# A change to a kernel

A Trainium2 kernel in Tile. Each change is traced through the code before it is run; then its result is given, and at the end why.

## The inputs

From the reference program:

~~~python
D_MODEL = 1024
BATCH = 1
SEQ = 512
DEPTH = 2
EXPAND = 2
D_MIX = EXPAND * D_MODEL
D_CONV = D_MIX // 2
D_RET = D_MIX - D_CONV
CONV_GROUPS = 8
CONV_K = 3
RET_HEADS = 8
RET_HEAD_DIM = D_RET // RET_HEADS
CHUNK = 128
ROPE_BASE = 10000.0
NORM_EPS = 1e-6
IN_COLS = 4 * D_CONV + 4 * D_RET
N_META = 16
EPS = 1e-6
SSD_D_INNER = 2 * D_MODEL
SSD_HEAD_DIM = 64
SSD_HEADS = SSD_D_INNER // SSD_HEAD_DIM
SSD_GROUPS = 8
SSD_HPG = SSD_HEADS // SSD_GROUPS
SSD_STATE = 128
SSD_CONV = 4
SSD_CHUNK = 128
SSD_CONV_DIM = SSD_D_INNER + 2 * SSD_GROUPS * SSD_STATE
SSD_IN_DIM = SSD_D_INNER + SSD_CONV_DIM + SSD_HEADS
MLA_HEADS = 16
MLA_NOPE = 64
MLA_ROPE = 32
MLA_V = 64
MLA_QK = MLA_NOPE + MLA_ROPE
MLA_Q_RANK = 384
MLA_KV_RANK = 256
MLA_IN_DIM = MLA_Q_RANK + MLA_KV_RANK + MLA_ROPE
ROPE_THETA = 10000.0
ATTN_BLOCK = 128
D_FF = 4 * D_MODEL
N_SSD_LAYERS = (DEPTH + 1) // 2
N_MLA_LAYERS = DEPTH // 2
_drawn_inputs = setup_inputs
def setup_inputs(seed=0):
    out = dict(first_inputs(seed))
    for name, value in second_inputs(seed + 1).items():
        if name != "x":
            out[name + "_2"] = value
    return out
def setup_inputs(seed=0):
    import zlib
    import numpy as np
    out = dict(_drawn_inputs(seed))
    spreads = {}
    factors = {'ln_mix_2': 3.541,
     'ln_mlp_2': 3.41,
     'ssd_conv_b_2': 3.505,
     'ssd_norm_2': 5.149,
     'mla_q_a_norm_2': 8.0,
     'mla_kv_a_norm_2': 8.0,
     'mla_q_norm_2': 8.0,
     'mla_k_norm_2': 8.0,
     'ssd_d_2': 4.262}
    for name, (base, spread) in spreads.items():
        noise = np.random.default_rng([zlib.crc32(name.encode()), seed]).standard_normal(out[name].shape)
        drawn = base * np.exp(spread * noise) if base else spread * noise
        out[name] = __import__('jax').numpy.asarray(drawn.astype(out[name].dtype))
    for name, factor in factors.items():
        out[name] = (out[name] * factor).astype(out[name].dtype)
    return out
~~~

## The kernel

This version passes the check below. Parts that the changes do not touch are left out, as marked.

~~~python
import math
from contextlib import ExitStack
import numpy as np
import concourse.bass as bass
import concourse.tile as tile
from concourse import mybir
F32 = mybir.dt.float32
F32R = mybir.dt.float32r
I32 = mybir.dt.int32
BF16 = mybir.dt.bfloat16
AF = mybir.ActivationFunctionType
ALU = mybir.AluOpType
PSUM = bass.MemoryType.PSUM
P = 128
D = 1024
SEQ = 512
META = 16
T2 = SEQ + META
HW = T2 // 2
EPS = 1e-6
RET_HEADS = 8
CAST = 2
# ... lines 23 to 25 left out
class Stream:
# ... lines 27 to 29 left out
        self.plan = []
        self.done = []
        self.pos = 0
    def add(self, key, loads, kt, cols, perm=None, rcols=None, eng=None):
        self.plan.append((key, loads, kt, cols, perm, rcols or cols, eng or self.nc.vector))
    def emit(self, i):
        if i < len(self.done):
            return
        nc = self.nc
        key, loads, kt, cols, perm, rcols, eng = self.plan[i]
        hi = self.pool.tile([P, 2048], F32R, tag="whi", name=f"whi{i}", bufs=2)
        lo = self.pool.tile([P, 2048], F32R, tag="wlo", name=f"wlo{i}", bufs=2)
        raw = self.pool.tile([P, 2048], F32, tag="wraw", name=f"wraw{i}", bufs=2)
# ... lines 43 to 65 stand in the diff
        while len(self.done) <= min(i + 1, len(self.plan) - 1):
            self.emit(len(self.done))
        self.pos += 1
        r = self.done[i]
        self.done[i] = None
        return r
def build(ctx, tc, a, stop=None):
    nc = tc.nc
    V = nc.vector
    out = a["out"]
    cp = ctx.enter_context(tc.tile_pool(name="cp", bufs=1))
    wp = ctx.enter_context(tc.tile_pool(name="wp", bufs=2))
# ... lines 78 to 80 left out
    ws = Stream(tc, wp)
    for l in range(2):
        w_in, w_out = a["w_in"][l], a["w_out"][l]
        for p in range(4):
            for nm, b0 in (("c", 1024), ("x", 2048), ("b", 0), ("z", 3072)):
                c0 = b0 + 256 * p
                ws.add((l, nm, p), [(0, w_in[:, c0 : c0 + 256])], 8, 256)
        for q in range(4):
            ws.add((l, "oa", q), [(0, w_out[:1024, 256 * q : 256 * q + 256])], 8, 256)
        for p in range(4):
            for nm, b0 in (("q", 4096), ("k", 5120), ("v", 6144), ("rz", 7168)):
                c0 = b0 + 256 * p
                ws.add((l, nm, p), [(0, w_in[:, c0 : c0 + 256])], 8, 256)
        for q in range(4):
            ws.add((l, "ob", q), [(0, w_out[1024:, 256 * q : 256 * q + 256])], 8, 256)
    sw_in, sw_out = a["ssd_w_in_2"][0], a["ssd_w_out_2"][0]
# ... lines 97 to 103 stand in the diff
        if g == 4:
            for q in range(4):
                ws.add(("so", 0, q), [(0, sw_out[:1024, 256 * q : 256 * q + 256])], 8, 256)
    for q in range(4):
        ws.add(("so", 1, q), [(0, sw_out[1024:1792, 256 * q : 256 * q + 256])], 6, 256)
    ws.add(("so", 2, 0), [(0, sw_out[1792:])], 2, 1024)
    def plan_mlp(i):
        up, dn = a["mlp_w_up_2"][i], a["mlp_w_down_2"][i]
        for f in range(4):
            for q in range(4):
                c0 = 1024 * f + 256 * q
# ... lines 115 to 118 left out
    mw_in, mw_q, mw_kv, mw_out = (a[n][0] for n in ("mla_w_in_2", "mla_w_q_b_2", "mla_w_kv_b_2", "mla_w_out_2"))
    for q in range(2):
        ws.add(("mi", q), [(0, mw_in[:, 256 * q : 256 * q + 256])], 8, 256)
    def perm_i(d, r):
        hv = [(d[:, :, 0:128], r[:, :, 0:128])]
# ... lines 124 to 128 left out
    def perm_q(d, r):
# ... lines 130 to 134 left out
        r = r.rearrange("p k (h c) -> p k h c", h=4)
        return [(d[:, :, 256 * i : 256 * i + 256].rearrange("p k (h c) -> p k h c", h=4),
                 r[:, :, :, 64 * i : 64 * i + 64]) for i in range(2)]
# ... lines 138 to 146 stand in the diff
    pairs = pair_ctx.enter_context(tc.tile_pool(name="pairs", bufs=1, space=PSUM))
    PB = [pairs.tile([P, 2, 512], F32, name=f"pb{i}") for i in range(2)]
    BANK = [PB[i // 2][:, i % 2] for i in range(4)] + side
    turn = [0, 0]
    def acc():
        turn[0] += 1
        return BANK[(turn[0] - 1) % 4]
    def acc2():
        turn[1] += 1
        return PB[(turn[1] - 1) % 2]
    ident = cp.tile([P, P], F32, name="ident")
    nc.scalar.dma_start(ident, a["c_ident"])
    ones = cp.tile([P, P], F32, name="ones")
# ... lines 160 to 162 left out
    tri = cp.tile([P, P], F32, name="tri")
    cols = cp.tile([P, 4], F32, name="cols")
    Rx = cp.tile([P, T2], F32, name="Rx")
    vec = cp.tile([P, 3 * P], F32, name="vec")
    xres = cp.tile([P, 8, T2], F32, name="xres")
    V_PRE, V_POST, V_CW, V_LNM, V_LNF = 0, 16, 32, 80, 96
    V_SCW, V_SCB, V_SNG, V_QA, V_KVA = 128, 256, 288, 304, 307
    class Operand:
        def __init__(self, name):
            self.t = [[xp.tile([P, 4, T2], F32R, tag=f"x{q}{i}", name=f"x{q}{i}_{name}") for i in range(2)]
                      for q in "hl"]
        def __call__(self, q, k, cs):
            return self.t[q][k // 4][:, k % 4, cs]
    def gcol(base, i):
        return vec[:, base + i : base + i + 1]
    def prep(X, k, cs, g, src=None):
        src = xres[:, k, cs] if src is None else src
        nc.scalar.activation(X(0, k, cs), src, AF.Identity, scale=g)
        V.scalar_tensor_tensor(X(1, k, cs), src, g, X(0, k, cs).bitcast(F32), ALU.mult, ALU.subtract)
    def mm3(outs, w, wsl, x, nk):
        for k in range(nk):
            for wq, xq in ((0, 0), (0, 1), (1, 0)):
                for ps, cs in outs:
                    nc.tensor.matmul(ps, w[wq][:, k, wsl], x(xq, k, cs), start=(k == 0 and wq + xq == 0),
                                     stop=(k == nk - 1 and wq == 1))
# ... lines 188 to 192 left out
    def mixop(mix):
        return lambda q, k, cs: mix[k][q][:, cs]
    def rsqrt_small(y, m, t):
        V.tensor_scalar(y.bitcast(I32), m.bitcast(I32), -0.5, 1597463007.0, ALU.mult, ALU.add)
        for _ in range(3):
# ... lines 198 to 204 left out
    def split(dst, src, cs, eng=V):
# ... lines 206 to 208 left out
    def sq_acc(mk, dst, k, src, name):
        if k == 0:
            nc.scalar.activation(dst, src, AF.Square)
        else:
            v = mk(name)[:, : src.shape[-1]]
            nc.scalar.activation(v, src, AF.Square)
            nc.gpsimd.tensor_tensor(dst, dst, v, ALU.add)
    def rstd(dst, sums, n, bank):
        ps = bank[:, : sums.shape[-1]]
        nc.tensor.matmul(ps, ones, sums, start=True, stop=True)
        rsqrt_mean(dst, ps, n)
    def rsqrt_mean(dst, ps, n):
        nc.scalar.activation(dst, ps, AF.Sqrt, bias=eps, scale=1.0 / n)
        V.reciprocal(dst, dst)
    def halves(t):
        return t.rearrange("p (h c) -> p h c", h=2)
    CS = QS = slice(META, T2)
    HS = (slice(0, HW), slice(HW, T2))
    PARTS = ((0, 256), (256, 512))
    FULL = ((0, 512),)
    MS = slice(0, SEQ)
# ... lines 230 to 241 stand in the diff
        sums = bp.tile([P, SEQ], F32, name="sums1")
        oS = bp.tile([P, 8, SEQ], F32, name="oS")
        rot = tc.dram_tile([2, P, SEQ], F32, name="rot")
        xraw = oS.rearrange("p k s -> p (k s)").rearrange("p (b d) -> p b d", b=4)
# ... lines 246 to 278 stand in the diff
                    ("ssd_conv_w_2", "o t (k p) -> (o t k) p", 128, 0), ("ssd_conv_b_2", "o (k p) -> (o k) p", 32, 1),
                    ("ssd_norm_2", "o (k p) -> (o k) p", 16, 1), ("mla_q_a_norm_2", "o (k p) -> (o k) p", 3, 1),
                    ("mla_kv_a_norm_2", "o (k p) -> (o k) p", 2, 1)):
# ... lines 282 to 287 stand in the diff
            mt = bp.tile([P, 4, 256], F32, tag="v", name="mt", bufs=2).rearrange("p a b -> p (a b)")
            nc.sync.dma_start(mt[:META], a["meta_tokens_2"])
            for k in range(8):
                nc.tensor.transpose(D1[:, META * k : META * k + META],
                                    mt[:META, P * k : P * k + P], ident[:META, :META])
            V.tensor_copy(xres[:, :, :META], D1[:, : 8 * META].rearrange("p (k t) -> p k t", k=8))
            msq = tmp("msq")
            V.tensor_tensor(msq[:, : 8 * META].rearrange("p (k t) -> p k t", k=8), xres[:, :, :META],
                            xres[:, :, :META], ALU.mult)
            V.tensor_reduce(msq[:, 256 : 256 + META], msq[:, : 8 * META].rearrange("p (k t) -> p t k", k=8),
# ... lines 298 to 304 stand in the diff
            V.tensor_scalar(ang, ang, cols[:, 0:1], None, ALU.mult)
            m12 = oS[:, 2]
# ... lines 307 to 309 left out
            m22 = oS[:, 3]
# ... lines 311 to 315 left out
            first = True
            for m, big in ((m12, 4096.0), (m22, 4194304.0)):
# ... lines 318 to 328 left out
                first = False
# ... lines 330 to 352 left out
        def dense(key, x, off=META):
            w = ws.next(key)
            res = []
            for n in range(2):
                ps = acc()
# ... lines 358 to 366 stand in the diff
                        ps = acc()[:, :256]
# ... lines 368 to 381 stand in the diff
                    for n, ps in dense((l, "c", p), X):
                        V.tensor_tensor(cR[n], ps, RR, ALU.mult)
                    for n, ps in dense((l, "x", p), X):
# ... lines 385 to 423 left out
            for p in range(4):
# ... lines 425 to 436 left out
                for b in range(0, 4, 2):
                    pss = [acc()[:, :256] for _ in range(2)]
                    for i in range(2):
                        t0 = META + P * (b + i)
# ... lines 441 to 444 left out
                for n, ps in dense((l, "rz", p), X):
                    s = tmp(f"rs{l}{p}{n}")
                    V.tensor_tensor(s, ps, R, ALU.mult)
                    nc.scalar.activation(s, s, AF.Silu)
                    sz.append(s)
                ss = bp.tile([P, 24], F32, tag="ss", name=f"ss{l}{p}", bufs=2)
# ... lines 451 to 477 stand in the diff
                    on = tmp(f"on{l}{h}")
                    for i in range(4):
                        nc.scalar.activation(on[:, P * i : P * i + P], op[:, P * i : P * i + P], AF.Identity,
                                             scale=ss[:, 8 + 4 * n + i : 9 + 4 * n + i])
                    tp = (C0, C1)[n]
                    for i in range(4):
                        nc.tensor.transpose(tp[:, P * i : P * i + P], on[:, P * i : P * i + P], ident)
# ... lines 485 to 488 left out
            Xn = Operand(f"n{l + 1}")
# ... lines 490 to 493 left out
            def residual(i, o0, o1):
                rp = tmp(f"rp{l}{o0}")[:, : o1 - o0]
                rsqrt_mean(rp, (C0, C1)[i][:, :256], D)
                xs = slice(META + o0, META + o1)
                sp_ = (D0, D1)[i][:, :256]
                for k in range(8):
                    eng = V if k % 2 == 0 else nc.gpsimd
                    eng.tensor_tensor(oS[:, k, o0:o1], oS[:, k, o0:o1], rp, ALU.mult)
                for k in range(8):
                    V.scalar_tensor_tensor(xres[:, k, xs], oS[:, k, o0:o1], gcol(V_POST, 8 * l + k),
                                           xres[:, k, xs], ALU.mult, ALU.add)
                    prep(Xn, k, xs, gcol(gbase, k))
                    sq = sqt(f"sqx{l}{k}{o0}")[:, :256]
# ... lines 507 to 512 stand in the diff
                    V.tensor_tensor(oS[:, k], ps, oS[:, k], ALU.add)
# ... lines 514 to 524 stand in the diff
                if u == 1:
                    residual(i, os_.start, os_.stop)
            X = Xn
# ... lines 528 to 538 stand in the diff
            rstd(dst[:, HS[i]], sm[:, HS[i]], n, banks[i])
    with ExitStack() as c2:
        sp = c2.enter_context(tc.tile_pool(name="sp", bufs=1))
        def tmp(name, tag="u", bufs=3):
            return sp.tile([P, T2], F32, tag=tag, name=name, bufs=bufs)
        CH = [(0, META)] + [(META + P * c, P) for c in range(4)]
        small = {n: sp.tile([P, 5, 32], F32, name=n) for n in ("dt", "acs", "wd", "cdec")}
        dt, acs, wd, cdec = (small[n] for n in ("dt", "acs", "wd", "cdec"))
        acsD = tc.dram_tile([32, T2], F32, name="acsD")
        dcol = sp.tile([P, 16], F32, name="dcol")
        for i in range(2):
# ... lines 550 to 555 stand in the diff
        nc.gpsimd.dma_start(ea, a["ssd_a_log_2"].partition_broadcast(P))
        nc.scalar.activation(ea, ea, AF.Exp)
        def conv_silu(ps, j, tag, name):
            u = tmp(f"u{name}")
            V.tensor_tensor(halves(u), ps, halves(Rx), ALU.mult)
            t = sp.tile([P, T2], F32, tag=tag, name=name, bufs=2)
            wc = [gcol(V_SCW, 32 * q + j) for q in range(4)]
            nc.scalar.activation(t, u, AF.Identity, scale=wc[3], bias=gcol(V_SCB, j))
            for q in (2, 1, 0):
                d = 3 - q
                V.scalar_tensor_tensor(t[:, d:], u[:, : T2 - d], wc[q], t[:, d:], ALU.mult, ALU.add)
            nc.scalar.activation(u, t, AF.Tanh)
# ... lines 568 to 578 stand in the diff
            f = [tmp(f"sf{i}", "sz", 3)[:, :160] for i in range(3)] + [tmp("sf3", "rb", 1)[:, :160]]
            x_, e_, s_, q_ = f
            V.memset(x_[:, :32], 0.0)
            V.tensor_copy(x_[:META, :32], D0[:META, :32])
            V.tensor_copy(x_[:, 32:], D0[:, 32:160])
            V.scalar_tensor_tensor(e_, x_, -1.0, x_, ALU.mult, ALU.max)
            nc.scalar.activation(e_, e_, AF.Exp, scale=-1.0)
            V.tensor_scalar(s_, e_, 2.0, None, ALU.add)
            V.reciprocal(s_, s_)
            V.tensor_tensor(s_, s_, e_, ALU.mult)
            V.tensor_tensor(e_, s_, s_, ALU.mult)
            V.tensor_scalar(q_, e_, 1.0 / 17.0, None, ALU.mult)
            for n in range(15, 1, -2):
                V.scalar_tensor_tensor(q_, q_, 1.0 / n, e_, ALU.add, ALU.mult)
            V.scalar_tensor_tensor(q_, q_, 1.0, s_, ALU.add, ALU.mult)
            V.tensor_scalar(x_, x_, 0.0, None, ALU.max)
            dtf = dt.rearrange("p c h -> p (c h)")
            V.scalar_tensor_tensor(dtf, q_, 2.0, x_, ALU.mult, ALU.add)
            V.tensor_scalar(dt[:, 0], dt[:, 0], cols[:, 2:3], None, ALU.mult)
            V.scalar_tensor_tensor(e_.rearrange("p (c h) -> p c h", c=5), dt, -1.0,
                                   ea.unsqueeze(1).to_broadcast([P, 5, 32]), ALU.mult, ALU.mult)
            cs_ps = D0
            nc.tensor.matmul(cs_ps[:, :160], tri, e_, start=True, stop=True)
            nc.tensor.matmul(cs_ps[:, 160:320], ones, e_, start=True, stop=True)
            acf, wdf, cdf = (t.rearrange("p c h -> p (c h)") for t in (acs, wd, cdec))
            V.tensor_copy(acf, cs_ps[:, :160])
            V.tensor_tensor(wdf, cs_ps[:, 160:320], acf, ALU.subtract)
            nc.scalar.activation(wdf, wdf, AF.Exp)
            V.tensor_tensor(wdf, wdf, dtf, ALU.mult)
            nc.scalar.activation(cdf, cs_ps[:, 160:320], AF.Exp)
            aT = tmp("aT")[:32]
            for c, (t0, W) in enumerate(CH):
                tp = (D0, D1)[c % 2][:32, :W]
                nc.tensor.transpose(tp, acs[:W, c, :], ident[:W, :W])
                V.tensor_copy(aT[:, t0 : t0 + W], tp)
            nc.gpsimd.dma_start(acsD, aT)
        mix = []
        def out_pass(i, mix):
# ... lines 617 to 623 stand in the diff
                ps = dense2(w, k if last else k % 2, mixop(mix), len(mix))
                xk = halves(xres[:, k])
                V.tensor_tensor(xk, ps, xk, ALU.add)
                if last:
                    prep(Xn, k, slice(0, T2), gcol(V_LNF, k))
# ... lines 629 to 638 stand in the diff
            w = ws.next(("sz", g))
            sz = []
            for n in range(2):
                t = tmp(f"sz{g}{n}", "sz", 3)
                ps = dense2(w, n, X, 8)
                u = tmp(f"zu{g}{n}")
                V.tensor_tensor(halves(u), ps, halves(Rx), ALU.mult)
                nc.scalar.activation(t, u, AF.Tanh, scale=0.5)
                V.scalar_tensor_tensor(t, t, 1.0, u, ALU.add, ALU.mult)
                sz.append(t)
            if g == 4:
                out_pass(0, mix)
                mix = []
# ... lines 652 to 657 stand in the diff
                if c in (0, 3):
                    y0 = t0
                    y = [C0, C1]
                ab = sp.tile([P, 4, P], F32, tag="ab", name=f"ab{nm}", bufs=3)
                nc.gpsimd.dma_start(ab[:, :, :W], acsD[hs, ts_].partition_broadcast(P))
                ctr = D0
                nc.tensor.matmul(ctr[:W, :W], Bs[:, ts_], Cs[:, ts_], start=True, stop=True)
# ... lines 665 to 670 left out
                M = sp.tile([P, 4, P], F32, tag="M", name=f"M{nm}", bufs=2)
# ... lines 672 to 674 left out
                nc.scalar.activation(M[:W, :, :W], M[:W, :, :W], AF.Exp, scale=-1.0)
                V.tensor_tensor(M[:W, :, :W], M[:W, :, :W], cb[:W, :W].unsqueeze(1).to_broadcast([W, 4, W]), ALU.mult)
                xd = sp.tile([P, 4, 64], F32, tag="xd", name=f"xd{nm}", bufs=2)
                xt = ctr[:W, P : 3 * P].rearrange("p (h e) -> p h e", h=4)
                V.tensor_tensor(xd[:W], xt, dt[:W, c, hs].unsqueeze(2).to_broadcast([W, 4, 64]), ALU.mult)
                if c > 0:
                    eb = sp.tile([P, 4, P], F32, tag="eb", name=f"eb{nm}", bufs=2)
# ... lines 682 to 693 stand in the diff
                    Bt = sp.tile([P, P], F32, tag="Bt", name=f"Bt{nm}", bufs=2)
                    nc.scalar.copy(Bt[:W], ctr[:W, 3 * P :])
                    st = D1
                    nc.tensor.matmul(st[:, :256], Bt[:W], xw[:W].rearrange("p h e -> p (h e)"), start=True, stop=True)
                    stv = st[:, :256].rearrange("p (h e) -> p h e", h=4)
                    nx = sp.tile([P, 4, 64], F32, tag="prev", name=f"pv{nm}", bufs=2)
# ... lines 700 to 704 left out
                    prev = nx
                if c in (2, 4):
                    ys = slice(y0, t0 + W)
                    for n in range(2):
                        V.scalar_tensor_tensor(gz[n][:, ys], xs[n][:, ys], dcol[:, 2 * g + n : 2 * g + n + 1],
                                               y[n][:, : t0 + W - y0], ALU.mult, ALU.add)
                        nc.gpsimd.tensor_tensor(gz[n][:, ys], gz[n][:, ys], sz[n][:, ys], ALU.mult)
# ... lines 712 to 731 stand in the diff
                nc.gpsimd.dma_start(d2, rs)
                nc.gpsimd.dma_start(rb, d2.rearrange("a b -> (a b)").partition_broadcast(P))
# ... lines 734 to 740 stand in the diff
                for i in range(2):
                    nc.scalar.activation(rb[:, HS[i]], bs[i][:, :HW], AF.Sqrt, bias=eps, scale=1.0 / 1024.0)
                    V.reciprocal(rb[:, HS[i]], rb[:, HS[i]])
            if g == 7:
                out_pass(1, mix)
                mix = []
# ... lines 747 to 751 left out
        Xn, sums = out_pass(2, mix)
        X = Xn
# ... lines 754 to 789 left out
    with ExitStack() as c3:
        mp = c3.enter_context(tc.tile_pool(name="mp", bufs=1))
        R2 = mp.tile([P, T2], F32, name="R2")
        V.tensor_tensor(R2, Rx, Rx, ALU.mult)
        sums = mp.tile([P, T2], F32, name="sums2")
        def tmp(name):
            return mp.tile([P, T2], F32, tag="r", name=name, bufs=3)
# ... lines 797 to 825 left out
        X = Xn
# ... lines 827 to 830 left out
    with c4:
        ap = c4.enter_context(tc.tile_pool(name="ap", bufs=1))
        def tmp(name, tag="tmp", bufs=4):
            return ap.tile([P, T2], F32, tag=tag, name=name, bufs=bufs)
# ... lines 835 to 857 left out
        ps = mdense(5)
# ... lines 859 to 867 left out
        mains = ctx.enter_context(tc.tile_pool(name="mains", bufs=1, space=PSUM))
        BANK[:4] = [mains.tile([P, 512], F32, name=f"main{i}") for i in range(4)]
        cyc = {"acc": [0, BANK[0:2]], "pt": [0, BANK[2:4]], "S": [0, BANK[4:7]]}
        def bank(kind):
            c = cyc[kind]
            c[0] += 1
            return c[1][(c[0] - 1) % len(c[1])]
# ... lines 875 to 882 left out
        tp = side[2]
        for j, c0 in enumerate(KC):
# ... lines 885 to 905 left out
        kS, kP, kR, kT, kU = (kn[:, i] for i in range(5))
# ... lines 907 to 914 left out
        def project(b):
# ... lines 916 to 933 left out
            row = ap.tile([P, SEQ], F32, tag="row", name=f"krow{b}", bufs=2)
# ... lines 935 to 956 left out
            for c in range(5):
                c0 = 0 if c == 0 else META + P * (c - 1)
# ... lines 959 to 973 left out
            row = ap.tile([P, SEQ], F32, tag="row", name=f"qrow{b}", bufs=2)
            nc.scalar.copy(row, rp)
            tp = bank("acc")
# ... lines 977 to 982 left out
            V.tensor_tensor(rm, tp.rearrange("p (i h c) -> p i h c", i=4, c=32)[:, :, :, 0],
                            Rl[:, 9:13].unsqueeze(2).to_broadcast([P, 4, 4]), ALU.mult)
            V.tensor_scalar(fl(rm), fl(rm), 1.0 / 96.0, EPS, ALU.mult, ALU.add)
            rsqrt_small(fl(rq), fl(rm), fl(rt_))
            V.tensor_tensor(rq, rq, Rl[:, 0:4].unsqueeze(2).to_broadcast([P, 4, 4]), ALU.mult)
            return Qh, Kh, v, rq
        mix = []
        def attend(b, Qh, Kh, v, rq):
            for hp in range(2):
                op = BANK[7]
                for i in range(4):
                    L = META + P * (i + 1)
                    n = P * (i + 1)
                    cs_ = [(0, L)] if L <= 512 else [(0, HW), (HW, T2)]
                    pts = []
                    for e in range(2):
                        h = 2 * hp + e
                        nm = f"{b}{h}{i}"
                        st = ap.tile([P, 8], F32, tag="st", name=f"st{nm}", bufs=4)
                        r_ = rq[:, i, h : h + 1]
                        sps = []
                        for j, (c0, c1_) in enumerate(cs_):
                            sp_ = bank("S")[:, : c1_ - c0]
# ... lines 1006 to 1021 left out
                        pt = ap.tile([P, 5 * P], F32, tag="pT", name=f"pT{nm}", bufs=3)
# ... lines 1023 to 1033 left out
                    for c in range(i + 2):
                        for e in range(2):
# ... lines 1036 to 1040 left out
                            else:
                                nc.tensor.matmul(o, v[:META, 0, 64 * h : 64 * h + 64], pts[e][:META, n : n + P],
                                                 start=False, stop=True)
# ... lines 1044 to 1066 stand in the diff
            dump(nc, a, xres, ident, BANK, xp)
            return
    with ExitStack() as c5:
        mp = c5.enter_context(tc.tile_pool(name="mq", bufs=1))
        R2 = mp.tile([P, SEQ], F32, name="R2b")
        V.tensor_tensor(R2, Rx[:, QS], Rx[:, QS], ALU.mult)
        rt = mp.tile([P, 4, D], F32, name="rt")
        for f in range(4):
            mix = []
            for q in range(4):
                w = ws.next(("up", 1, f, q))
                for n in range(2):
                    nm = f"{f}{q}{n}"
# ... lines 1080 to 1089 left out
            if f == 0:
                for b in range(4):
                    for hh in range(2):
                        tp = BANK[4 + hh]
# ... lines 1094 to 1124 left out
def constants():
    f = np.float32
    inv = np.array(INV_FREQ, np.uint32).view(f)
    cols = np.zeros((P, 4), f)
# ... lines 1129 to 1144 left out
            gsel[(r1, r2, r2, r1)[blk], P + p] = (1.0, 1.0, -1.0, 1.0)[blk]
            gsel[(r1, r2)[blk % 2], 2 * P + p] = 1.0
    rinv = f(1.0) / (f(10000.0) ** (np.arange(0, 32, 2, dtype=f) / f(32.0)))
# ... lines 1148 to 1158 stand in the diff
        "mla_w_kv_b_2", "mla_q_norm_2", "mla_k_norm_2", "mla_w_out_2", "mlp_w_up_2", "mlp_w_down_2"]
def kernel(**inputs):
    import concourse.bacc as bacc
# ... lines 1162 to 1164 left out
    host = {n: np.ascontiguousarray(inputs[n]) for n in _INS}
# ... lines 1166 to 1175 left out
~~~

## The check

Each version is built for the chip and then run in the instruction-level simulator with its race detector on. The run must end, and the outputs must be finite and agree with the reference within bounds. A version can fail by a data race, a semaphore race, a deadlock, NaN or inf, wrong values, a read of memory that it has not written, or a refusal by the build. The simulator fills memory that was never written with NaN and refuses most reads of bytes that still belong to an earlier tile. Tile gives a tile its slot at its first write; tiles of one tag take their slots in the order in which the code first writes them, while other ready work may be reordered; a deadlock over slots is found when the kernel is built.

## Change 1, to the kernel above

~~~diff
--- before.py
+++ after.py
@@ -43,23 +43,21 @@
         rv = raw[:, : kt * rcols].rearrange("p (k c) -> p k c", k=kt)
         hv = hi[:, : kt * cols].rearrange("p (k c) -> p k c", k=kt)
         lv = lo[:, : kt * cols].rearrange("p (k c) -> p k c", k=kt)
-        wid = 0
         for c0, src in loads:
-            wid = max(wid, c0 + src.shape[1])
             nc.sync.dma_start(rv[:, :, c0 : c0 + src.shape[1]], src.rearrange("(k p) c -> p k c", p=P))
         if perm is not None:
             for (hd, rs), (ld, _) in zip(perm(hv, rv), perm(lv, rv)):
                 nc.scalar.copy(hd, rs)
                 eng.tensor_tensor(ld, rs, hd.bitcast(F32), ALU.subtract)
         else:
-            if wid < cols:
-                nc.vector.memset(hv[:, :, wid:].bitcast(F32), 0.0)
-                nc.vector.memset(lv[:, :, wid:].bitcast(F32), 0.0)
             for k0 in range(0, kt, CAST):
-                s = (slice(None), slice(k0, min(kt, k0 + CAST)), slice(0, wid))
+                s = (slice(None), slice(k0, min(kt, k0 + CAST)))
                 nc.scalar.copy(hv[s], rv[s])
                 eng.tensor_tensor(lv[s], rv[s], hv[s].bitcast(F32), ALU.subtract)
         self.done.append((hv, lv))
+    def peek(self, key):
+        assert self.plan[self.pos][0] == key
+        return self.done[self.pos]
     def next(self, key):
         i = self.pos
         assert self.plan[i][0] == key, (self.plan[i][0], key)
@@ -97,7 +95,7 @@
     for g in range(8):
         ws.add(("sx", g), [(0, sw_in[:, 2048 + 256 * g : 2304 + 256 * g])], 8, 256)
         if g == 0:
-            ws.add("dt", [(0, sw_in[:, 6144:6176])], 8, P)
+            ws.add("dt", [(0, sw_in[:, 6144:6176])], 8, 32)
         ws.add(("sbc", g), [(0, sw_in[:, 4096 + P * g : 4096 + P * g + P]),
                             (P, sw_in[:, 5120 + P * g : 5120 + P * g + P])], 8, 256)
         ws.add(("sz", g), [(0, sw_in[:, 256 * g : 256 * g + 256])], 8, 256)
@@ -138,9 +136,10 @@
     ws.add(("mi", 2), [(0, mw_in[:, 512:672])], 8, 256, perm_i, 160)
     for b in range(4):
         ws.add(("kvb", b), [(0, mw_kv[:, 512 * b : 512 * b + 512])], 2, 512, perm_kv, 512)
-        ws.add(("qb", b), [(0, mw_q[:, 384 * b : 384 * b + 384])], 3, 512, perm_q, 384, nc.gpsimd)
-    for q in range(4):
-        ws.add(("mo", q), [(0, mw_out[:, 256 * q : 256 * q + 256])], 8, 256)
+        ws.add(("qb", b), [(0, mw_q[:, 384 * b : 384 * b + 384])], 3, 512, perm_q, 384, nc.vector if b < 3 else nc.gpsimd)
+    for i in range(2):
+        for q in range(2):
+            ws.add(("mo", i, q), [(0, mw_out[512 * i : 512 * i + 512, 512 * q : 512 * q + 512])], 4, 512)
     plan_mlp(1)
     side = [psum.tile([P, 512], F32, name=f"side{i}") for i in range(4)]
     pair_ctx = ctx.enter_context(ExitStack())
@@ -230,12 +229,13 @@
     HI, LO = slice(64, P), slice(0, 64)
     with ExitStack() as c1:
         bp = c1.enter_context(tc.tile_pool(name="bp", bufs=1))
-        def tmp(name, bufs=8):
+        def tmp(name, bufs=7):
             return bp.tile([P, 512], F32, tag="tmp", name=name, bufs=bufs)
         def sqt(name):
             return bp.tile([P, 512], F32, tag="sqt", name=name, bufs=2)
         C0, C1, D0, D1 = BANK[4:]
         R = bp.tile([P, SEQ], F32, name="R")
+        rc = bp.tile([P, 32], F32, name="rc")
         RR = CR = bp.tile([P, SEQ], F32, name="CR")
         SR = bp.tile([P, SEQ], F32, name="SR")
         Rt = bp.tile([P, 4], F32, name="Rt")
@@ -246,33 +246,39 @@
         def rows(dst, names):
             r0 = 0
             for nm, pat, n in names:
-                nc.scalar.dma_start(dst[r0 : r0 + n], a[nm].rearrange(pat, p=P))
+                nc.scalar.dma_start(dst[r0 : r0 + n, :P], a[nm].rearrange(pat, p=P))
                 r0 += n
-        vrow = bp.tile([P, P], F32, tag="pt2", name="vrow", bufs=1)
-        V.memset(vrow, 0.0)
-        rows(vrow, (("pre_norm", "l (k p) -> (l k) p", 16), ("post_norm", "l (k p) -> (l k) p", 16),
-                    ("conv_w", "l t (k p) -> (l t k) p", 48), ("ln_mix_2", "l (k p) -> (l k) p", 16),
-                    ("ln_mlp_2", "l (k p) -> (l k) p", 16)))
+        vrow = bp.tile([16, 384], F32, tag="st", name="vrow0", bufs=1)
+        rows(vrow, (("pre_norm", "l (k p) -> (l k) p", 16),))
         for h in range(4):
             nc.sync.dma_start(xraw[:, h], a["x"][0, P * h : P * h + P])
             if h == 1:
                 ws.emit(0)
+        vrow1 = bp.tile([96, 512], F32, tag="pm", name="vrow1", bufs=2)
+        rows(vrow1, (("post_norm", "l (k p) -> (l k) p", 16), ("conv_w", "l t (k p) -> (l t k) p", 48),
+                     ("ln_mix_2", "l (k p) -> (l k) p", 16), ("ln_mlp_2", "l (k p) -> (l k) p", 16)))
         nc.scalar.dma_start(cols, a["c_cols"])
-        nc.tensor.transpose(D0[:, :P], vrow, ident)
-        V.tensor_copy(vec[:, :P], D0[:, :P])
+        nc.tensor.transpose(D0[:, :16], vrow[:, :P], ident[:16, :16])
+        V.tensor_copy(vec[:, :16], D0[:, :16])
         X = Operand("l0")
-        for i, (o0, o1) in enumerate(PARTS):
+        def load_x(i):
+            o0, o1 = PARTS[i]
             cs = slice(META + o0, META + o1)
             for k in range(8):
-                tp = acc()[:, :256]
+                tp = side[(k + 1) % 4][:, :256]
                 for b in range(2):
                     nc.tensor.transpose(tp[:, P * b : P * b + P], xraw[:, 2 * i + b, P * k : P * k + P], ident)
                 V.tensor_copy(xres[:, k, cs], tp)
                 prep(X, k, cs, gcol(V_PRE, k))
+            for k in range(8):
                 sq_acc(sqt, sums[:, o0:o1], k, xres[:, k, cs], f"sq0_{k}{i}")
             rstd(R[:, o0:o1], sums[:, o0:o1], D, (C0, C1)[i])
+            V.tensor_tensor(RR[:, o0:o1], R[:, o0:o1], R[:, o0:o1], ALU.mult)
+            if i == 1:
+                nc.tensor.transpose(D0[:, :96], vrow1[:, :P], ident[:96, :96])
+                V.tensor_copy(vec[:, 16:112], D0[:, :96])
         def late_vectors():
-            vr = bp.tile([P, 384], F32, tag="pt1", name="vrow2", bufs=1)
+            vr = bp.tile([P, 384], F32, tag="kt", name="vrow2", bufs=1)
             V.memset(vr[:, P : 2 * P], 0.0)
             r0 = 0
             for nm, pat, n, c in (
@@ -282,6 +288,7 @@
                 nc.sync.dma_start(vr[r0 : r0 + n, P * c : P * c + P], a[nm].rearrange(pat, p=P))
                 r0 = (r0 + n) % P
             nc.sync.dma_start(tri, a["c_tri"])
+            nc.sync.dma_start(rc, a["c_rc"])
             for i in range(2):
                 nc.tensor.transpose(D0[:, P * i : P * i + P], vr[:, P * i : P * i + P], ident)
             V.tensor_copy(vec[:, P:], D0[:, : 2 * P])
@@ -298,7 +305,7 @@
                             mybir.AxisListType.X, ALU.add)
             rstd(Rx[:, :META], msq[:, 256 : 256 + META], D, D1)
         def rotary_tables():
-            pos = bp.tile([P, SEQ], I32, tag="tmp", name="pos", bufs=8)
+            pos = bp.tile([P, SEQ], I32, tag="tmp", name="pos", bufs=7)
             nc.sync.dma_start(pos, a["positions"].partition_broadcast(P).rearrange("q o s -> q (o s)"))
             ang = oS[:, 1]
             V.tensor_copy(ang, pos)
@@ -358,9 +365,11 @@
                 mm3([(ps, slice(off, off + SEQ))], w, slice(P * n, P * n + P), x, 8)
                 res.append((n, ps))
             return res
-        def duo(keys, x, off=META):
+        def duo(keys, x, off=META, ahead=None):
             us = [ws.next(key) for key in keys]
             for i, (o0, o1) in enumerate(PARTS):
+                if ahead:
+                    ahead(i)
                 for u, w in enumerate(us):
                     res = []
                     for n in range(2):
@@ -368,14 +377,14 @@
                         mm3([(ps, slice(off + o0, off + o1))], w, slice(P * n, P * n + P), x, 8)
                         res.append(ps)
                     yield i, slice(o0, o1), u, res
+        def ch(t, c):
+            return t[:, P * c : P * c + P]
         for l in range(2):
             mixc = []
-            V.tensor_tensor(RR[:, :256], R[:, :256], R[:, :256], ALU.mult)
-            V.tensor_tensor(RR[:, 256:], R[:, 256:], R[:, 256:], ALU.mult)
             for p in range(4):
                 cR = [tmp(f"cR{l}{p}{n}") for n in range(2)]
                 if p == 0:
-                    for _, os_, u, pss in duo([(l, "c", 0), (l, "x", 0)], X):
+                    for _, os_, u, pss in duo([(l, "c", 0), (l, "x", 0)], X, META, load_x if l == 0 else None):
                         for n in range(2):
                             V.tensor_tensor(cR[n][:, os_], pss[n], (RR, cR[n])[u][:, os_], ALU.mult)
                 else:
@@ -451,27 +460,40 @@
                 for n in range(2):
                     h = 2 * p + n
                     qT, kT = qk[n], qk[2 + n]
-                    dec = tmp(f"dec{l}{h}")
-                    nc.gpsimd.dma_start(dec, a["c_decay"][h])
-                    pt = []
-                    for j in range(4):
-                        wd = 512 - P * j
-                        sp_ = (C0, C1)[j % 2][:, :wd]
-                        nc.tensor.matmul(sp_, kT[:, P * j : P * j + P], qT[:, P * j :], start=True, stop=True)
-                        t = bp.tile([P, wd], F32, tag=f"pt{j}", name=f"pt{l}{h}{j}", bufs=1)
-                        V.tensor_tensor(t, sp_, dec[:, :wd], ALU.mult)
-                        pt.append(t)
+                    g128 = (1.0 - 2.0 ** (-5 - h)) ** P
+                    A, B = ((C0, C1), (C1, C0))[n]
+                    for c in range(4):
+                        nc.tensor.matmul(ch(A, c), ch(kT, c), ch(qT, c), start=True, stop=True)
+                    pm = bp.tile([P, 512], F32, tag="pm", name=f"pm{l}{h}", bufs=2)
+                    V.scalar_tensor_tensor(pm.rearrange("p (c i) -> p c i", c=4),
+                                           A.rearrange("p (c i) -> p c i", c=4), rc[:, h : h + 1],
+                                           tri[:, None, :].to_broadcast([P, 4, P]), ALU.mult, ALU.mult)
+                    for c in range(3):
+                        nc.tensor.transpose(ch(B, c), ch(kT, c), ident)
+                    kt = bp.tile([P, 384], F32, tag="kt", name=f"kt{l}{h}", bufs=1)
+                    nc.scalar.activation(kt, B[:, :384], AF.Identity, scale=rc[:, 8 + h : 9 + h])
+                    for c in range(3):
+                        nc.tensor.matmul(ch(A, c), ch(kt, c), v[:, c, P * n : P * n + P], start=True, stop=True)
+                    st = bp.tile([P, 384], F32, tag="st", name=f"st{l}{h}", bufs=1)
+                    nc.scalar.copy(ch(st, 0), ch(A, 0))
+                    for c in range(1, 3):
+                        V.scalar_tensor_tensor(ch(st, c), ch(st, c - 1), g128, ch(A, c), ALU.mult, ALU.add)
                     op = (D0, D1)[n]
-                    for i in range(4):
-                        for j in range(i + 1):
-                            nc.tensor.matmul(op[:, P * i : P * i + P], pt[j][:, P * (i - j) : P * (i - j) + P],
-                                             v[:, j, P * n : P * n + P], start=(j == 0), stop=(j == i))
+                    for c in range(4):
+                        nc.tensor.matmul(ch(op, c), ch(pm, c), v[:, c, P * n : P * n + P], start=True, stop=(c == 0))
+                        if c:
+                            nc.tensor.matmul(ch(op, c), ch(qT, c), ch(st, c - 1), start=False, stop=True)
                     sqd = sqt(f"sqd{l}{h}")
                     for i in range(4):
-                        nc.scalar.activation(sqd[:, P * i : P * i + P], op[:, P * i : P * i + P], AF.Square,
+                        nc.scalar.activation(ch(sqd, i), ch(op, i), AF.Square,
                                              accum_out=ss[:, 4 * n + i : 4 * n + i + 1])
-                V.tensor_scalar(ss[:, :8], ss[:, :8], 1.0 / P, EPS, ALU.mult, ALU.add)
+                    V.tensor_scalar(ss[:, 4 * n : 4 * n + 4], ss[:, 4 * n : 4 * n + 4], rc[:, 16 + h : 17 + h], EPS,
+                                    ALU.mult, ALU.add)
                 rsqrt_small(ss[:, 8:16], ss[:, :8], ss[:, 16:])
+                for n in range(2):
+                    h = 2 * p + n
+                    V.tensor_scalar(ss[:, 8 + 4 * n : 12 + 4 * n], ss[:, 8 + 4 * n : 12 + 4 * n],
+                                    rc[:, 24 + h : 25 + h], None, ALU.mult)
                 for n in range(2):
                     h = 2 * p + n
                     op = (D0, D1)[n]
@@ -507,6 +529,8 @@
                     nc.scalar.activation(sq, xres[:, k, xs], AF.Square)
                     nc.tensor.matmul(sp_, ones, sq, start=(k == 0), stop=(k == 7))
                 rsqrt_mean(R[:, o0:o1] if l == 0 else Rx[:, xs], sp_, D)
+                if l == 0:
+                    V.tensor_tensor(RR[:, o0:o1], R[:, o0:o1], R[:, o0:o1], ALU.mult)
             for q in range(2):
                 for n, ps in dense((l, "ob", q), mixop(mixr), 0):
                     k = 2 * q + n
@@ -514,11 +538,14 @@
                     sq_acc(sqt, sums, k, oS[:, k], f"sqo{l}{k}")
             for i, os_, u, pss in duo([(l, "ob", 2), (l, "ob", 3)], mixop(mixr), 0):
                 sp_ = (C0, C1)[i][:, :256]
-                if u == 0:
-                    nc.tensor.matmul(sp_, ones, sums[:, os_], start=True, stop=False)
                 for n in range(2):
                     k = 4 + 2 * u + n
                     V.tensor_tensor(oS[:, k, os_], pss[n], oS[:, k, os_], ALU.add)
+                    if u == 0:
+                        sq_acc(sqt, sums[:, os_], k, oS[:, k, os_], f"sqp{l}{k}{i}")
+                        continue
+                    if k == 6:
+                        nc.tensor.matmul(sp_, ones, sums[:, os_], start=True, stop=False)
                     sq = sqt(f"sqp{l}{k}{i}")[:, :256]
                     nc.scalar.activation(sq, oS[:, k, os_], AF.Square)
                     nc.tensor.matmul(sp_, ones, sq, start=False, stop=(k == 7))
@@ -528,11 +555,10 @@
             if stop == f"b1_{l}":
                 dump(nc, a, xres, ident, BANK, bp)
                 return
-    def dense2(w, n, x, nk, late=False):
+    def dense2(w, n, x, nk):
         ps = acc2()
         outs = [(ps[:, i, :HW], HS[i]) for i in range(2)]
-        for o in ([outs] if not late else [[outs[0]], [outs[1]]]):
-            mm3(o, w, slice(P * n, P * n + P), x, nk)
+        mm3(outs, w, slice(P * n, P * n + P), x, nk)
         return ps[:, :, :HW]
     def rstd2(dst, sm, n, banks):
         for i in range(2):
@@ -550,6 +576,9 @@
             nc.gpsimd.dma_start(
                 dcol[64 * i : 64 * i + 64, :],
                 a["ssd_d_2"][0].rearrange("(j two) -> two j", two=2)[i : i + 1].partition_broadcast(64))
+        e1 = sp.tile([P, 32], F32, name="e1")
+        V.memset(e1, 0.0)
+        V.memset(e1[:, 0:1], 1.0)
         dtb = sp.tile([32, 1], F32, name="dtb")
         nc.gpsimd.dma_start(dtb, a["ssd_dt_bias_2"].rearrange("o h -> h o"))
         ea = sp.tile([P, 32], F32, name="ea")
@@ -568,11 +597,19 @@
             V.scalar_tensor_tensor(t, u, 1.0, t, ALU.add, ALU.mult)
             return t
         V.tensor_scalar(vec[:, V_SCW : V_SNG + 16], vec[:, V_SCW : V_SNG + 16], 0.5, None, ALU.mult)
-        def steps():
-            w = ws.next("dt")
-            ps = dense2(w, 0, X, 8)
+        def first():
+            w = ws.next(("sx", 0))
+            wd_ = ws.peek("dt")
+            pss = [acc2() for _ in range(2)]
             dT = tmp("dT")[:32]
-            V.tensor_tensor(halves(dT), ps[:32], halves(Rx)[:32], ALU.mult)
+            for i in range(2):
+                for n in range(2):
+                    mm3([(pss[n][:, i, :HW], HS[i])], w, slice(P * n, P * n + P), X, 8)
+                mm3([((C0, C1)[i][:32, :HW], HS[i])], wd_, slice(0, 32), X, 8)
+                V.tensor_tensor(dT[:, HS[i]], (C0, C1)[i][:32, :HW], Rx[:32, HS[i]], ALU.mult)
+            ws.next("dt")
+            return [ps[:, :, :HW] for ps in pss], dT
+        def steps(dT):
             nc.scalar.activation(dT, dT, AF.Identity, bias=dtb)
             for c, (t0, W) in enumerate(CH):
                 nc.tensor.transpose(D0[:W, 32 * c : 32 * c + 32], dT[:, t0 : t0 + W], ident[:32, :32])
@@ -617,7 +654,7 @@
             last = i == 2
             if last:
                 Xn = Operand("m0")
-                sums = tmp("sums", "gq", 1)
+                sums = tmp("sums", "gq", 2)
             for k in range(8):
                 if k % 2 == 0 and not (last and k):
                     w = ws.next(("so", i, k // 2))
@@ -629,10 +666,12 @@
                     sq_acc(tmp, sums, k, xres[:, k], f"ssq{k}")
             return (Xn, sums) if last else None
         for g in range(8):
-            w = ws.next(("sx", g))
-            xs = [conv_silu(dense2(w, n, X, 8, g == 0), 2 * g + n, f"xs{n}", f"xs{g}{n}") for n in range(2)]
             if g == 0:
-                steps()
+                pss, dT = first()
+            else:
+                w = ws.next(("sx", g))
+                pss = [dense2(w, n, X, 8) for n in range(2)]
+            xs = [conv_silu(ps, 2 * g + n, f"xs{n}", f"xs{g}{n}") for n, ps in enumerate(pss)]
             w = ws.next(("sbc", g))
             Bs = conv_silu(dense2(w, 0, X, 8), 16 + g, "Bs", f"Bs{g}")
             Cs = conv_silu(dense2(w, 1, X, 8), 24 + g, "Cs", f"Cs{g}")
@@ -652,6 +691,8 @@
             gz = [tmp(f"gz{g}{n}", "gz", 3) for n in range(2)]
             prev = None
             hs = slice(4 * g, 4 * g + 4)
+            if g == 0:
+                steps(dT)
             for c, (t0, W) in enumerate(CH):
                 ts_ = slice(t0, t0 + W)
                 nm = f"{g}_{c}"
@@ -682,12 +723,14 @@
                     nc.scalar.activation(eb, ab, AF.Exp)
                     nc.gpsimd.tensor_tensor(eb, eb, Cs[:, ts_].unsqueeze(1).to_broadcast([P, 4, P]), ALU.mult)
                 for n in range(2):
-                    for i in range(2):
-                        h = 2 * n + i
-                        o = y[n][64 * i : 64 * i + 64, t0 - y0 : t0 - y0 + W]
-                        nc.tensor.matmul(o, xd[:W, h], M[:W, h, :W], start=True, stop=(c == 0))
-                        if c > 0:
-                            nc.tensor.matmul(o, prev[:, h], eb[:, h], start=False, stop=True)
+                    for cross in range(2 if c > 0 else 1):
+                        for i in range(2):
+                            h = 2 * n + i
+                            o = y[n][64 * i : 64 * i + 64, t0 - y0 : t0 - y0 + W]
+                            if not cross:
+                                nc.tensor.matmul(o, xd[:W, h], M[:W, h, :W], start=True, stop=(c == 0))
+                            else:
+                                nc.tensor.matmul(o, prev[:, h], eb[:, h], start=False, stop=True)
                 if c < 4:
                     xw = sp.tile([P, 4, 64], F32, tag="xw", name=f"xw{nm}", bufs=2)
                     V.tensor_tensor(xw[:W], xt, wd[:W, c, hs].unsqueeze(2).to_broadcast([W, 4, 64]), ALU.mult)
@@ -712,20 +755,19 @@
             sqs = []
             rb = tmp(f"rb{g}", "rb", 1)
             if g < 7:
-                sp2 = D1
+                sq = [tmp(f"gq{g}{n}", "gq", 2) for n in range(2)]
                 for n in range(2):
-                    sq = tmp(f"gq{g}{n}", "gq", 1)
-                    nc.scalar.activation(sq, gz[n], AF.Square)
-                    for i in range(2):
-                        nc.tensor.matmul(sp2[64 * i : 64 * i + 1, :HW], ones[:, 0:1], sq[:, HS[i]], start=(n == 0),
-                                         stop=(n == 1))
-                row = rb[0:1]
-                for i in range(2):
-                    nc.scalar.copy(row[:, HS[i]], sp2[64 * i : 64 * i + 1, :HW])
+                    nc.scalar.activation(sq[n], gz[n], AF.Square)
+                V.tensor_tensor(sq[0], sq[0], sq[1], ALU.add)
+                for i in range(4):
+                    nc.tensor.matmul(D1[32 * i : 32 * i + 32, :132], e1, sq[0][:, 132 * i : 132 * i + 132],
+                                     start=True, stop=True)
+                row = sp.tile([P, 132], F32, tag="row", name=f"row{g}", bufs=1)
+                nc.scalar.copy(row, D1[:, :132])
                 rs, rm, rt_ = (sp.tile([48, 11], F32, tag=f"rs{i}", name=f"rs{g}{i}", bufs=2) for i in range(3))
                 d1 = tc.dram_tile([48, 11], F32, name=f"gd{g}")
                 d2 = tc.dram_tile([48, 11], F32, name=f"ge{g}")
-                nc.gpsimd.dma_start(d1.rearrange("a b -> (a b)").unsqueeze(0), row)
+                nc.gpsimd.dma_start(d1.rearrange("(q a) b -> q (a b)", q=4), row.rearrange("(q r) c -> q r c", r=32)[:, 0])
                 nc.gpsimd.dma_start(rm, d1)
                 V.tensor_scalar(rm, rm, 1.0 / 1024.0, EPS, ALU.mult, ALU.add)
                 rsqrt_small(rs, rm, rt_)
@@ -734,7 +776,7 @@
             else:
                 bs = [C0, C1]
                 for n in range(2):
-                    sq = tmp(f"gq{g}{n}", "gq", 1)
+                    sq = tmp(f"gq{g}{n}", "gq", 2)
                     nc.scalar.activation(sq, gz[n], AF.Square)
                     for i in range(2):
                         nc.tensor.matmul(bs[i][:, :HW], ones, sq[:, HS[i]], start=(n == 0), stop=(n == 1))
@@ -1044,23 +1086,28 @@
                 m = mix_tile(f"a{b}{hp}")
                 split(m, op, slice(0, SEQ))
                 mix.append(m)
+        cyc["acc"][1] = BANK[:4]
         cur = project(0)
         for b in range(4):
             nxt = project(b + 1) if b < 3 else None
+            cyc["acc"][1] = BANK[:2]
             attend(b, *cur)
             cur = nxt
-        Xn = Operand("m1")
-        sums = tmp("asums")[:, :SEQ]
-        for q in range(4):
-            w = ws.next(("mo", q))
-            for n in range(2):
-                ps = acc()
-                mm3([(ps, slice(0, SEQ))], w, slice(P * n, P * n + P), mixop(mix), 8)
-                k = 2 * q + n
+        for i, ks in enumerate((mix[:4], mix[4:])):
+            if i == 1:
+                Xn = Operand("m1")
+                sums = tmp("asums")[:, :SEQ]
+            per = 4
+            for k in range(8):
+                if k % per == 0:
+                    w = ws.next(("mo", i, k // per))
+                ps = acc() if i else bank("acc")
+                mm3([(ps, slice(0, SEQ))], w, slice(P * (k % per), P * (k % per) + P), mixop(ks), len(ks))
                 xk = xres[:, k, QS]
                 V.tensor_tensor(xk, ps, xk, ALU.add)
-                prep(Xn, k, QS, gcol(V_LNF, 8 + k))
-                sq_acc(tmp, sums, k, xk, f"asq{k}")
+                if i == 1:
+                    prep(Xn, k, QS, gcol(V_LNF, 8 + k))
+                    sq_acc(tmp, sums, k, xk, f"asq{k}")
         X = Xn
         rstd(Rx[:, QS], sums, D, BANK[4])
         if stop == "mla":
@@ -1148,11 +1195,12 @@
     ang = (np.arange(T2, dtype=f)[None, :] * rinv[np.arange(64) % 16, None]).astype(np.float64)
     co, si = np.cos(ang), np.sin(ang)
     rope = np.stack([np.concatenate([co[:32], si[32:]]), co, si]).astype(f)
-    lg = np.log1p(-np.exp2(-5.0 - np.arange(RET_HEADS, dtype=np.float64)))
-    d = np.arange(512)[None, :] - np.arange(P)[:, None]
-    dec = np.where(d >= 0, np.exp(lg[:, None, None] * np.maximum(d, 0)[None]), 0.0) * P ** -0.5
+    gam = 1.0 - np.exp2(-5.0 - np.arange(RET_HEADS, dtype=np.float64))[None, :]
+    j = np.arange(P)[:, None]
+    rc = np.concatenate([gam ** -(j + 1.0) * P ** -0.5, gam ** (P - 1.0 - j) * P ** -0.5,
+                         gam ** (2.0 * (j + 1)) / P, gam ** (j + 1.0)], axis=1)
     return {"c_ident": np.eye(P, dtype=f), "c_cols": cols, "c_sel": sel, "c_gsel": gsel, "c_rope": rope,
-            "c_tri": np.triu(np.ones((P, P), f)), "c_decay": dec.astype(f)}
+            "c_tri": np.triu(np.ones((P, P), f)), "c_rc": rc.astype(f)}
 _INS = ["x", "positions", "pre_norm", "w_in", "conv_w", "w_out", "post_norm", "meta_tokens_2", "ln_mix_2",
         "ln_mlp_2", "ssd_w_in_2", "ssd_conv_w_2", "ssd_conv_b_2", "ssd_dt_bias_2", "ssd_a_log_2", "ssd_d_2",
         "ssd_norm_2", "ssd_w_out_2", "mla_w_in_2", "mla_q_a_norm_2", "mla_w_q_b_2", "mla_kv_a_norm_2",
~~~

### Trace

**Step 1. The diff in order.**
- `Stream.emit`: zero fill and `wid` go; `peek` is added.
- Plan: `"dt"` has 32 columns; `qb` changes engine; `mo` becomes four loads of 4 x 512.
- c1 pool: `tmp` 8 to 7 slots, new `rc`; `vrow`/`vrow1`/`vrow2` take tags `st`/`pm`/`kt`; `x` loading becomes `load_x`, called from `duo`, on the side banks.
- Retention: the decay matrix gives way to chunks with state (`pm`, `kt`, `st`, `rc`).
- `residual` writes RR; the last `duo` sums k = 4, 5 through `sq_acc`.
- `dense2` loses `late`; new `e1`, `first()`, `steps(dT)`; `gq` has 2 slots.
- g loop: `first()` replaces `steps()` after the xs, and `steps(dT)` runs just before the chunk loop.
- y matmuls are reordered; the row statistic uses `e1`, D1 and `row`.
- MLA: `cyc["acc"]` varies, output projection in two halves. Constants: `c_rc`.

**Step 2. Weights for dt.** `next(("sx", 0))` emits entries up to i+1 and advances `pos`, so `done[pos]` in `peek` is the dt entry. hv is [P, 8, 32], fully cast in four trips of CAST = 2. `slice(0, 32)` gives an output of 32 partitions by 264 columns, 1056 bytes of a 2048-byte bank. The removed fill covered columns 32 to 127, which no longer exist.

**Step 3. Vectors.** Row counts 16 + 48 + 16 + 16 = 96 match `vec[:, 16:112]`, and the offsets 16, 32, 80, 96 stay as V_POST, V_CW, V_LNM and V_LNF. Only V_PRE columns are read by `load_x` before the second copy. The callers of `late_vectors` and `rotary_tables` are left out, so the order of `tri`, `rc` and the oS alias cannot be checked further.

**Step 4. Can `duo` block `load_x`?** `ws.next` on c then x emits entry 2, whose hi tile needs entry 0's slot, before `load_x` is issued. That cast is not ready, and Tile may place other ready work first. The passing kernel needed this already: its eight `acc()` uses over 4 banks needed vector reads coded after that cast. X tiles and `sqt` do not share the stream's tags. No cycle here.

**Step 5. Retention arithmetic.** The within-chunk weight is gamma^-(j+1) P^-0.5 and the state weight gamma^(127-j) P^-0.5. Multiplying each row by gamma^(i+1) gives gamma^(i-j) within the chunk and gamma^(i+128-j) across. `rc[:, 16+h]` carries the square divided by P, and `rc[:, 24+h]` the factor after the root. `st[c] = g128*st[c-1] + S_c` is right. For c = 0 the group is one matmul with start and stop; for c > 0 a start matmul is followed at once by its accumulating partner, so another column's start clears no bits still needed, which is the zero-region rule the Trainium skill states for a bank. `scalar_tensor_tensor` has one PSUM tensor, A; tri is in SBUF. Bytes: 2048 + 5120 leave, 7168 + 128 arrive, a growth of 128 before padding.

**Step 6. Residual.** k = 4, 5 add into `sums[:, os_]`; at k = 6 the ones matmul starts, and squares 6 and 7 accumulate, stop at 7. All eight are counted once.

**Step 7. `first()` and the tag `u`.** dT takes one of three `u` slots and now lives until `steps(dT)`. Are the convs starved? The u of xs0, xs1, Bs, Cs and the two zu tiles are each released within their own operations, so two slots suffice. Inside `steps`, aT takes one more `u`. This closes.

**Step 8. The tag `sz`, g = 0.** `steps` still holds `f = [tmp(f"sf{i}", "sz", 3)[:, :160] for i in range(3)]`. Before the change it ran after the xs, with no sz tile live. Now the code first runs `t = tmp(f"sz{g}{n}", "sz", 3)` for n = 0, 1, each written by the Tanh activation. Two of three slots are then taken.
The last readers of these tiles are `nc.gpsimd.tensor_tensor(gz[n][:, ys], gz[n][:, ys], sz[n][:, ys], ALU.mult)` at c = 2 and c = 4.
Then `steps(dT)`: `V.memset(x_[:, :32], 0.0)` takes the third slot for sf0. `V.scalar_tensor_tensor(e_, x_, -1.0, ...)` is the first write of sf1 and needs a fourth slot.

**Step 9. Can any slot free itself?** sf0 is last read by `V.scalar_tensor_tensor(dtf, q_, 2.0, x_, ...)`; q_ is built from e_, so sf0 frees only after sf1 exists. sz00 and sz01 free only after the chunk loop reaches c = 4. Chunk 0 already needs `dt[:W, c, hs]` for xd and `acsD` for ab, both produced in `steps`, after e_. Could sf tiles be written first instead? Tiles of one tag are first written in code order, so sz00 and sz01 come before. Reordering other work adds no slot. The cycle is e_ to slot, slot to gz product, gz product to y, y to dt and acsD, dt and acsD to e_.

**Step 10. Is the tag private to another pool or size?** Both uses go through the same `tmp` on `sp`, with tag `"sz"` and bufs 3. The fourth list member, sf3, uses `rb`, and does not help. s_ would need a fifth slot.

**Step 11. Row statistic.** `e1` is zeroed, column 0 set to 1, so partition 32i of D1 holds the sum for columns 132i to 132i+131, and 4 x 132 = 528 = T2. The column starts 0, 32, 64, 96 are legal positions. The DMA source takes partitions 0, 32, 64, 96 through dim 0, and d1 viewed as (4, 132) matches. Both `gq` tiles fit two slots.

**Step 12. The y matmuls.** For n and h, i = 0 and 1 lie on partitions 0 to 63 and 64 to 127, different quadrants, so the second start does not clear the first group's bits. Each cross matmul follows its own start.

**Step 13. MLA.** `mo` holds 4 x 512 = 2048 columns; per = 4 gives q = 0, 1 in plan order. Both halves add into xres, and prep runs only for i = 1. BANK[2:4] shared with "pt" is ordered by tile dependencies.

**Step 14. Weighing.** The slot cycle of Steps 8 and 9 is independent of schedule and is met while the build allocates slots, before any value is computed. The other places closed or rest on unseen lines. The forecast is a deadlock over the `sz` slots at g = 0.

Verdict before the run: it deadlocks (chance of passing: 4 in 100).

### Result

The version deadlocked.

~~~text
DeadlockException: Deadlock detected!
Tile sf1_8156 (needed by I-8162, InstTensorScalarPtr from kernel.py::621) is waiting for a slot of tag 'sz' of pool 'sp' (bufs=3); all of that tag's slots are held by sf0_8155, sz00_8041, sz01_8094.
Tile whi87_8666 (needed by I-8670, InstTensorCopy from kernel.py::55) is waiting for a slot of tag 'whi' of pool 'wp' (bufs=2); all of that tag's slots are held by whi85_8413, whi86_8540.
Tile wraw89_9128 (needed by I-9129, InstDMACopy from kernel.py::47) is waiting for a slot of tag 'wraw' of pool 'wp' (bufs=2); all of that tag's slots are held by wraw87_8668, wraw88_9001.
If the tiles on a line above must be live at the same time, raise bufs= for their tag or give some of them another tag.
  line 1219, in kernel: with tile.TileContext(nc) as tc:
~~~

## Trying a fix

Steps 8 and 9 found it: `sf1_8156` waits on tag `sz`, whose three slots `sf0_8155`, `sz00_8041` and `sz01_8094` hold; the `whi87` and `wraw89` waits follow. The moved `steps(dT)` sets it off. Its scratch needs three other slots; `gz` has them, unwritten until c = 2.

~~~diff
--- before.py
+++ after.py
@@ -614,5 +614,5 @@
             for c, (t0, W) in enumerate(CH):
                 nc.tensor.transpose(D0[:W, 32 * c : 32 * c + 32], dT[:, t0 : t0 + W], ident[:32, :32])
-            f = [tmp(f"sf{i}", "sz", 3)[:, :160] for i in range(3)] + [tmp("sf3", "rb", 1)[:, :160]]
+            f = [tmp(f"sf{i}", "gz", 3)[:, :160] for i in range(3)] + [tmp("sf3", "rb", 1)[:, :160]]
             x_, e_, s_, q_ = f
             V.memset(x_[:, :32], 0.0)
~~~

At g = 0 the three scratch tiles take the three `gz` slots and release them within `steps`. The `gz` tiles, though requested earlier, are first written at c = 2, after `steps` in code order, so no cycle returns. Shape and slot count match, so no space is added. The remaining risk is a fault hidden by the deadlock: the retention, the strided `row` DMA or the shared MLA banks. Chance of passing: 85 in 100.

The patched version passed the check.

The pass confirms that the `sz` slots were the fault and the check found no second one behind them; the patched version was not run on a chip. The patch cures the fault. It gives up no part of the change: each read of the scratch already precedes the first `gz` write through `dt`, `wd` and `acs`. Calling `steps(dT)` before the sz tiles should also break the cycle, by the same count, but that was not run. No hunk was tested alone.

## Why change 1 failed

The rule comes from the terms of the check and the code: tiles of one tag are first written in code order. A tile beyond `bufs` therefore waits for the release of an earlier one, and that release must not depend on the waiting tile. Before the change, `steps()` ran straight after the xs, so its three `sz` tiles came and went before the first sz tile of g = 0 was written.

On a chip. The build stops while the instructions are being ordered, so no program exists and nothing reaches a chip.

The trace in hindsight. Steps 8 and 9 decided it and hold, and Step 10's count also stands, since `s_` is `sf2`, a fifth tile of the tag.

Step 3 rested on left-out callers of `late_vectors` and `rotary_tables`. Steps 4 and 13 leaned on Tile's ordering rather than a printed line. The failing run did not settle the doubts of Steps 3 and 13. The patched version changes one line and keeps `load_x`, the chunked retention, `first()`, the late `steps(dT)`, the `e1` row statistic and the split output projection. Its pass supports Steps 3 to 7 and 11 to 13 within the simulator, the long life of `dT` in Step 7 included, though it tests none of them alone.

To carry over. When a block is moved later past other tiles of a tag it shares, count the tag's live tiles at the new place against `bufs`, and check whether the tiles already held wait on what the moved block produces.
